# A change to a kernel

A Trainium2 kernel in Tile. Each change is traced through the code before it is run; then its result is given, and at the end why.

## The inputs

From the reference program:

~~~python
D_MODEL = 1024
BATCH = 1
SEQ = 1024
DEPTH = 1
GRID_W = 64
N_HEADS = 8
HEAD_DIM = 64
ATTN_WIDTH = N_HEADS * HEAD_DIM
CONV_WIDTH = D_MODEL // 2
CONV_K = 3
WIN_ROWS_MAX = 8
WIN_COLS = 16
Q_COL_BLOCK = 16
KEY_COL_SPAN = 32
D_FF = 4 * D_MODEL
EPS = 1e-6
NEG_INF = -1e30
PROJ_SPLITS = [ATTN_WIDTH, ATTN_WIDTH, ATTN_WIDTH, CONV_WIDTH, CONV_WIDTH, CONV_WIDTH, D_MODEL]
PROJ_WIDTH = 3 * ATTN_WIDTH + 3 * CONV_WIDTH + 2 * D_MODEL
kernel_name = "hybrid_natten2d_shortconv_gated_encoder"
_drawn_inputs = setup_inputs
def setup_inputs(seed: int = 0) -> dict:
    key = jax.random.key(seed)
    ks = jax.random.split(key, 16)
    f32 = jnp.float32
    def nrm(k, shape, scale):
        return jax.random.normal(k, shape, f32) * scale
    return {
        "x": nrm(ks[0], (BATCH, SEQ, D_MODEL), 1.0),
        "norm1_g": 1.0 + nrm(ks[1], (DEPTH, D_MODEL), 0.02),
        "w_in": nrm(ks[2], (DEPTH, D_MODEL, PROJ_WIDTH), D_MODEL ** -0.5),
        "q_norm_g": 1.0 + nrm(ks[3], (DEPTH, HEAD_DIM), 0.02),
        "k_norm_g": 1.0 + nrm(ks[4], (DEPTH, HEAD_DIM), 0.02),
        "rpb": nrm(ks[5], (DEPTH, N_HEADS, 2 * WIN_ROWS_MAX - 1, 2 * WIN_COLS - 1), 0.5),
        "conv_w": nrm(ks[6], (DEPTH, CONV_K, CONV_WIDTH), CONV_K ** -0.5),
        "w_attn_branch": nrm(ks[7], (DEPTH, ATTN_WIDTH, D_MODEL), ATTN_WIDTH ** -0.5),
        "w_conv_branch": nrm(ks[8], (DEPTH, CONV_WIDTH, D_MODEL), CONV_WIDTH ** -0.5),
        "w_o": nrm(ks[9], (DEPTH, D_MODEL, D_MODEL), D_MODEL ** -0.5),
        "norm2_g": 1.0 + nrm(ks[10], (DEPTH, D_MODEL), 0.02),
        "w_mlp_in": nrm(ks[11], (DEPTH, D_MODEL, D_FF), D_MODEL ** -0.5),
        "w_mlp_out": nrm(ks[12], (DEPTH, D_FF, D_MODEL), D_FF ** -0.5),
    }
def setup_inputs(seed=0):
    import zlib
    import numpy as np
    out = dict(_drawn_inputs(seed))
    spreads = {}
    factors = {'norm1_g': 2.842, 'q_norm_g': 22.906, 'k_norm_g': 28.354, 'norm2_g': 12.19, 'rpb': 34.065}
    for name, (base, spread) in spreads.items():
        noise = np.random.default_rng([zlib.crc32(name.encode()), seed]).standard_normal(out[name].shape)
        drawn = base * np.exp(spread * noise) if base else spread * noise
        out[name] = __import__('jax').numpy.asarray(drawn.astype(out[name].dtype))
    for name, factor in factors.items():
        out[name] = (out[name] * factor).astype(out[name].dtype)
    return out
~~~

## The kernel

This version passes the check below.

~~~python
from contextlib import ExitStack
from itertools import islice
import numpy as np
import concourse.bass as bass
import concourse.tile as tile
from concourse import mybir
from concourse.bass_isa import ReduceOp
from concourse._compat import with_exitstack
F32 = mybir.dt.float32
F16 = mybir.dt.float16
I32 = mybir.dt.int32
AF = mybir.ActivationFunctionType
OP = mybir.AluOpType
AX = mybir.AxisListType.X
D = 1024
S = 1024
H = 8
HD = 64
FF = 4096
EPS = 1e-6
NEG = -1e30
EXP = 0x7F800000
def plan():
    def block(w, groups, per=2, tiles=8, first=0):
        return [(w, first + k, per, groups) for k in range(0, tiles, per)]
    p = [(("V", j), block("w_in", [(1024 + 256 * j, 256)], 4)) for j in range(2)]
    p += [(("Q", 0), block("w_in", [(0, 512)])), (("K", 0), block("w_in", [(512, 512)]))]
    p += [(("C", j), block("w_in", [(c + 128 * j, 128) for c in (2048, 2560, 1536)])) for j in range(4)]
    for j in range(4):
        p.append((("G", j), block("w_in", [(3072 + 256 * j, 256), (4096 + 256 * j, 256)])))
        p += [((k, j), block(w, [(256 * j, 256)], 4, 4)) for k, w in (("A", "w_a"), ("B", "w_b"))]
    p += [(("O", j), block("w_o", [(512 * j, 512)])) for j in range(2)]
    for j in range(9):
        if j < 8:
            p.append((("1", j), block("w_1", [(512 * j, 512)])))
        if j > 0:
            p.append((("2", j - 1), block("w_2", [(0, 1024)], 1, 4, 4 * (j - 1))))
    return p
@with_exitstack
def encoder_block(ctx: ExitStack, tc: tile.TileContext, x, weights, g1, gq, gk, rel, masks, conv_w, g2, out):
    nc = tc.nc
    V, A, G, T, SP = nc.vector, nc.scalar, nc.gpsimd, nc.tensor, nc.sync
    base = ctx.enter_context(tc.tile_pool(name="base", bufs=1))
    rawp = ctx.enter_context(tc.tile_pool(name="rawp", bufs=5))
    wsp = ctx.enter_context(tc.tile_pool(name="wsp", bufs=2))
    psum = ctx.enter_context(tc.tile_pool(name="psum", bufs=2, space=bass.MemoryType.PSUM))
    ctx.enter_context(tc.manual_schedule())
    def bank(tag):
        return psum.tile([128, 512], F32, name="ps_" + tag, tag=tag)
    def bank16(tag):
        return psum.tile([128, 1024], F16, name="ps16_" + tag, tag=tag)
    ring, rc = ["d", "s", "o", "t"], [0]
    def anybank():
        rc[0] += 1
        return bank(ring[rc[0] % 4])
    sc = base.tile([128, 512], F32, name="sc")
    sci = sc.bitcast(I32)
    area = {"keep": [0, 0, 128], "prep": [128, 128, 224], "tmp": [224, 224, 512]}
    def cols_of(kind, n):
        a = area[kind]
        if a[1] + n > a[2]:
            assert kind != "keep"
            a[1] = a[0]
        a[1] += n
        return slice(a[1] - n, a[1])
    def keep(n=1):
        return cols_of("keep", n)
    def tmp(n=1):
        return cols_of("tmp", n)
    def at(c, i, n=1):
        return slice(c.start + i, c.start + i + n)
    def mul(a, b, out=None):
        out = out or tmp(a.stop - a.start)
        V.tensor_tensor(sc[:, out], sc[:, a], sc[:, b], op=OP.mult)
        return out
    def pow2(mx, top, s, inv, floor=True):
        if floor:
            V.tensor_scalar(sc[:, mx], sc[:, mx], 1e-30, None, op0=OP.max)
            yield
        V.tensor_scalar(sci[:, inv], sci[:, mx], EXP, None, op0=OP.bitwise_and)
        yield
        V.tensor_scalar(sci[:, s], sci[:, inv], -1.0, float((254 + top) << 23), op0=OP.mult, op1=OP.add)
        V.tensor_scalar(sci[:, inv], sci[:, inv], 1.0, float(-top * (1 << 23)), op0=OP.mult, op1=OP.add)
        yield
    fg, bg = [], []
    def advance(g):
        try:
            next(g)
            return True
        except StopIteration:
            return False
    def step(n=1):
        for _ in range(n):
            for g in list(fg):
                if not advance(g):
                    fg.remove(g)
    def tick(n=1):
        for _ in range(n):
            while bg and not advance(bg[0]):
                bg.pop(0)
    def drain():
        while fg:
            step()
    def flush():
        while bg:
            tick()
            step()
    late = []
    def unit(mms, post=None, steps=0, ticks=0):
        for ps, l, r, a, b in mms:
            T.matmul(ps, l, r, start=a, stop=b)
        settle()
        if post:
            late.append(post)
        for i in range(max(steps, ticks)):
            if i < steps:
                step()
            if i < ticks:
                tick()
    def settle():
        while late:
            late.pop(0)()
    wpool = {"ws": wsp}
    loads, loaded, done, vhome = [], [0], [0], []
    def load_upto(n):
        while loaded[0] < min(n, len(loads)):
            ch, p, o = loads[loaded[0]]
            loaded[0] += 1
            t = rawp.tile([128, 1024], F32, name="raw")
            m = ch.widths[p][0] * ch.widths[p][1]
            SP.dma_start(t[:, :m], bass.AP(tensor=weights.tensor, offset=weights.offset + o, ap=[[m, 128], [1, m]]))
            ch.raw.append(t)
    class Chunk:
        def __init__(self, widths, tag="ws", rows=None, half=None):
            self.tag, self.rows, self.widths = tag, rows, widths
            self.raw, self.ready, self.half = [], rows is None, half
        def prep(self):
            n = len(self.widths)
            nk = sum(k for k, _ in self.widths)
            rm, a, b, s = (cols_of("prep", i) for i in (nk, 1, 1, 1))
            self.inv = keep()
            o = 0
            for p, (k, w) in enumerate(self.widths):
                V.tensor_reduce(sc[:, at(rm, o, k)], self.raw[p][:, :k * w].rearrange("p (k w) -> p k w", k=k),
                                axis=AX, op=OP.max, apply_absolute_value=True)
                o += k
                yield
            if self.rows is not None:
                while not self.ready:
                    yield
                mul(rm, self.rows, rm)
                yield
            V.tensor_reduce(sc[:, a], sc[:, rm], axis=AX, op=OP.max)
            G.partition_all_reduce(sc[:, b], sc[:, a], 128, ReduceOp.max)
            yield
            yield from pow2(b, 14, s, self.inv)
            if self.rows is not None:
                V.tensor_scalar(sc[:, rm], sc[:, self.rows], sc[:, s], None, op0=OP.mult)
                yield
            tot = sum(k * w for k, w in self.widths)
            if self.half is not None:
                if not self.half:
                    vhome.append(wsp.tile([128, 2, 2, tot], F16, name="w16_v", tag="ws"))
                self.parts = vhome[0][:, self.half]
            else:
                self.parts = wpool[self.tag].tile([128, 2, tot], F16, name="w16_" + self.tag, tag=self.tag)
            f = o = 0
            todo = []
            for p, (k, w) in enumerate(self.widths):
                if self.rows is None:
                    todo.append((p, [(0, k * w, s.start)], f))
                else:
                    todo.append((p, [(i * w, w, rm.start + o + i) for i in range(k)], f))
                f += k * w
                o += k
            prev = None
            for it in todo + [None]:
                if prev:
                    p, parts, f = prev
                    for o, m, c in parts:
                        V.scalar_tensor_tensor(self.parts[:, 1, f + o:f + o + m], self.raw[p][:, o:o + m],
                                               sc[:, c:c + 1], self.parts[:, 0, f + o:f + o + m],
                                               op0=OP.mult, op1=OP.subtract)
                    done[0] += 1
                    load_upto(done[0] + 5)
                if it:
                    p, parts, f = it
                    for o, m, c in parts:
                        A.activation(self.parts[:, 0, f + o:f + o + m], self.raw[p][:, o:o + m], AF.Copy,
                                     scale=sc[:, c:c + 1])
                prev = it
                yield
    def push(*chunks):
        for ch in chunks:
            bg.append(ch.prep())
    rowsA, rowsB, rowsM = keep(4), keep(4), keep(8)
    rowsH = [keep(4) for _ in range(8)]
    rows = {"A": lambda j: rowsA, "B": lambda j: rowsB, "O": lambda j: rowsM, "2": lambda j: rowsH[j]}
    chunks, offset = {}, 0
    for (kind, j), pieces in plan():
        ch = chunks[kind, j] = Chunk([(nk, sum(n for _, n in cs)) for _, _, nk, cs in pieces],
                                     {"A": "wa", "B": "wb"}.get(kind, "ws"),
                                     rows[kind](j) if kind in rows else None, j if kind == "V" else None)
        for p, (k, w) in enumerate(ch.widths):
            loads.append((ch, p, offset))
            offset += 128 * k * w
    cV, cConv, cG, cA, cB, cO, c1, c2 = ([chunks[k, j] for j in range(n)] for k, n in
                                         (("V", 2), ("C", 4), ("G", 4), ("A", 4), ("B", 4), ("O", 2), ("1", 8),
                                          ("2", 8)))
    cQ, cK = chunks["Q", 0], chunks["K", 0]
    pqk, pln = ExitStack(), ExitStack()
    wqk = pqk.enter_context(tc.tile_pool(name="pqk", bufs=2, side="right"))
    w1p = pln.enter_context(tc.tile_pool(name="pln", bufs=2, side="right"))
    xt = {}
    def load_x(b):
        xt[b] = w1p.tile([128, D], F32, name="xt", bufs=3)
        SP.dma_start(xt[b], x[b * 128:(b + 1) * 128, :])
    def bcast(dst, src, n):
        SP.dma_start(dst, bass.AP(tensor=src.tensor, offset=src.offset, ap=[[0, 128], [1, n]]))
    gt = w1p.tile([128, D], F32, name="gt", bufs=1)
    gqk = base.tile([128, 2, HD], F32, name="gqk")
    cw = base.tile([128, 4, 3], F32, name="cw")
    mk = base.tile([128, 2, 384], F32, name="mk")
    load_x(0)
    bcast(gt, g1, D)
    load_upto(2)
    load_x(1)
    load_upto(4)
    load_x(2)
    bcast(gqk[:, 0], gq, HD)
    bcast(gqk[:, 1], gk, HD)
    load_upto(5)
    SP.dma_start(cw, conv_w)
    SP.dma_start(mk, masks)
    idi = w1p.tile([128, 128], I32, name="idi", bufs=1)
    ident = base.tile([128, 128], F16, name="ident")
    G.iota(idi, pattern=[[1, 128]], base=0, channel_multiplier=-1)
    V.tensor_scalar(ident, idi, 0.0, None, op0=OP.is_equal)
    UT = base.tile([128, 2, 8, S], F16, name="uT", tag="U")
    QD = base.tile([128, 4, 2, 2, S], F16, name="qD", tag="Q")
    KD = base.tile([128, 8, S], F16, name="kD", tag="K")
    VT = base.tile([128, 8, 2, 512], F16, name="vT", tag="V")
    def gain(g, top, s, inv):
        m = tmp()
        V.tensor_reduce(sc[:, m], g, axis=AX, op=OP.max, apply_absolute_value=True)
        yield
        V.tensor_scalar(sc[:, m], sc[:, m], 2.0 ** -20, None, op0=OP.max)
        yield
        yield from pow2(m, top, s, inv, floor=False)
    def rstd(ss, n, y):
        k = ss.stop - ss.start
        v, q = tmp(k), tmp(k)
        V.tensor_scalar(sc[:, v], sc[:, ss], 1.0 / n, EPS, op0=OP.mult, op1=OP.add)
        A.activation(sc[:, q], sc[:, v], AF.Sqrt)
        yield
        V.reciprocal(sc[:, y], sc[:, q])
        yield
        V.scalar_tensor_tensor(sc[:, q], sc[:, y], -0.5, sc[:, y], op0=OP.mult, op1=OP.mult)
        yield
        mul(q, v, q)
        yield
        V.scalar_tensor_tensor(sc[:, y], sc[:, q], 1.5, sc[:, y], op0=OP.add, op1=OP.mult)
        yield
    def ln_vec(pool, xin, g, s, res, eng):
        us = pool.tile([128, D], F32, name="us")
        ss, y = tmp(), tmp()
        A.activation(us, xin, AF.Square, accum_out=sc[:, ss])
        yield
        yield from rstd(ss, D, y)
        mul(y, s, y)
        yield
        V.scalar_tensor_tensor(us, xin, sc[:, y], g, op0=OP.mult, op1=OP.mult)
        u16 = pool.tile([128, 2, D], F16, name="u16")
        A.activation(u16[:, 0], us, AF.Copy)
        yield
        eng.tensor_tensor(u16[:, 1], us, u16[:, 0], op=OP.subtract)
        res.append(u16)
    def ln_trans(u16, b, dst):
        for s in range(2):
            pt = bank16("t")
            for k in range(8):
                T.transpose(pt[:, k * 128:(k + 1) * 128], u16[:, s, k * 128:(k + 1) * 128], ident)
            o = dst[:, s, :, b * 128:(b + 1) * 128]
            i = pt.rearrange("p (k t) -> p k t", k=8)
            if s == 0:
                A.activation(o, i, AF.Copy)
            else:
                V.tensor_copy(o, i)
    PASSES = ((0, 0), (0, 1), (1, 0))
    def group(ps, pairs):
        return [(ps, l, r, i == 0, i == len(pairs) - 1) for i, (l, r) in enumerate(pairs)]
    def tok_mms(ps, act, b, ch, nk, w, c, n=512):
        return group(ps, [(act(sa, k)[:, b * 128:(b + 1) * 128], ch.parts[:, sw, k * w + c:k * w + c + n])
                          for k in range(nk) for sa, sw in PASSES])
    def ch_mms(ps, act, half, ch, nk, w, c):
        return group(ps, [(ch.parts[:, sw, k * w + c:k * w + c + 128], act(sa, k)[:, half * 512:half * 512 + 512])
                          for k in range(nk) for sw, sa in PASSES])
    actU = lambda s, k: UT[:, s, k]
    su, isu = keep(), keep()
    sgq, isgq, sgk, isgk = (keep() for _ in range(4))
    u16 = [[] for _ in range(8)]
    fg.append(gain(gt, 9, su, isu))
    fg.append(ln_vec(w1p, xt[0], gt, su, u16[0], G))
    step(5)
    push(cV[0])
    while fg:
        step(1)
        tick(1)
    fg.append(ln_vec(w1p, xt[1], gt, su, u16[1], G))
    ln_trans(u16[0][0], 0, UT)
    while bg:
        tick()
        step()
    drain()
    load_x(3)
    push(cV[1])
    fg.append(gain(gqk[:, 0], 11, sgq, isgq))
    fg.append(gain(gqk[:, 1], 11, sgk, isgk))
    def v_unit(b, j, steps, ticks):
        ps = bank("ds"[j])
        def post():
            hi, lo = (VT[:, b, s, 256 * j:256 * j + 256] for s in range(2))
            A.activation(hi, ps[:, :256], AF.Copy, scale=2.0 ** -20)
            V.scalar_tensor_tensor(lo, ps[:, :256], 2.0 ** -20, hi, op0=OP.mult, op1=OP.subtract)
        unit(tok_mms(ps[:, :256], actU, b, cV[j], 8, 256, 0, 256), post, steps, ticks)
    for b in range(8):
        if b + 2 < 8:
            fg.append(ln_vec(w1p, xt[b + 2], gt, su, u16[b + 2], G))
        v_unit(b, 0, 5, 4)
        if b == 1:
            flush()
            push(cQ)
            v_unit(0, 1, 2, 1)
        if b + 1 < 8:
            while not u16[b + 1]:
                step()
            ln_trans(u16[b + 1][0], b + 1, UT)
        if b >= 1:
            v_unit(b, 1, 5, 2)
        if b + 4 < 8:
            load_x(b + 4)
    drain()
    flush()
    pln.close()
    base2 = ctx.enter_context(tc.tile_pool(name="base2", bufs=1))
    BT = base2.tile([128, 2, 4, S], F16, name="bT", tag="B")
    pbias = ExitStack()
    wbias = pbias.enter_context(tc.tile_pool(name="pbias", bufs=2))
    cneg, cinv = keep(), keep()
    mul(isgq, isgk, cneg)
    mul(sgq, sgk, cinv)
    V.tensor_scalar(sc[:, cneg], sc[:, cneg], -0.125, None, op0=OP.mult)
    V.tensor_scalar(sc[:, cinv], sc[:, cinv], 8.0, None, op0=OP.mult)
    def bias_load(p):
        t = wbias.tile([128, 2, 3, 128], F32, name="bias")
        for r in range(16):
            o = (15 - r) * 8
            SP.dma_start(t[8 * r:8 * r + 8], rel[:, 2 * p:2 * p + 2, :, o:o + 128])
        m = wbias.tile([128, 2, 384], F32, name="biasm")
        return t, m
    def bias_make(t, m, e):
        te = t[:, e].rearrange("p b k -> p (b k)")
        V.scalar_tensor_tensor(te, te, sc[:, cinv], mk[:, 0], op0=OP.mult, op1=OP.add)
        G.tensor_tensor(m[:, e], te, mk[:, 1], op=OP.add)
    bias = {0: bias_load(0)}
    def qk_vec(ps, inv, g, sg, kind, res):
        qs = wqk.tile([128, 512], F32, name="qs", bufs=2)
        sq = wqk.tile([128, 512], F32, name="sq", bufs=1)
        A.activation(qs, ps, AF.Copy, scale=sc[:, inv])
        A.activation(sq, qs, AF.Square)
        yield
        ss, y = tmp(8), tmp(8)
        V.tensor_reduce(sc[:, ss], sq.rearrange("p (h d) -> p h d", h=8), axis=AX, op=OP.add)
        yield
        yield from rstd(ss, HD, y)
        V.tensor_scalar(sc[:, y], sc[:, y], sc[:, sg], None, op0=OP.mult)
        yield
        q3 = qs.rearrange("p (h d) -> p h d", h=8)
        V.tensor_tensor(q3, q3, sc[:, y][:, :, None].to_broadcast([128, 8, HD]), op=OP.mult)
        yield
        V.tensor_tensor(q3, q3, g[:, None, :].to_broadcast([128, 8, HD]), op=OP.mult)
        if kind == "q":
            t = wqk.tile([128, 2, 8, HD], F16, name="q16")
            hi, lo = t[:, 0], t[:, 1]
        else:
            t = wqk.tile([128, 8, 2, HD], F16, name="k16")
            hi, lo = t[:, :, 0], t[:, :, 1]
        A.activation(hi, q3, AF.Copy)
        yield
        V.tensor_tensor(lo, q3, hi, op=OP.subtract)
        res.append(t)
    def q_trans(t, b):
        pt = bank16("t")
        p4 = pt.rearrange("p (a s t) -> p a s t", a=4, s=2)
        for a in range(4):
            for s in range(2):
                T.transpose(p4[:, a, s], t[:, s, 2 * a:2 * a + 2].rearrange("p h d -> p (h d)"), ident)
        tok = slice(b * 128, (b + 1) * 128)
        def post():
            A.activation(QD[0:64, :, 0, :, tok], p4[0:64], AF.Copy)
            V.tensor_copy(QD[64:128, :, 1, :, tok], p4[64:128])
        late.append(post)
    def k_trans(t, b):
        pt = bank16("t")
        for h in range(8):
            T.transpose(pt[:, h * 128:(h + 1) * 128], t[:, h].rearrange("p s d -> p (s d)"), ident)
        late.append(lambda: A.activation(KD[:, :, b * 128:(b + 1) * 128],
                                         pt.rearrange("p (h t) -> p h t", h=8), AF.Copy))
    def dup():
        for a in range(4):
            SP.dma_start(QD[64:128, a, 0], QD[0:64, a, 0])
            SP.dma_start(QD[0:64, a, 1], QD[64:128, a, 1])
    q16 = {}
    todo = [("q", b) for b in range(8)] + [("k", b) for b in range(8)]
    def finish_qk(n):
        kind, b = todo[n]
        while not q16[n]:
            step()
        (q_trans if kind == "q" else k_trans)(q16.pop(n)[0], b)
    iqk = {}
    for n, (kind, b) in enumerate(todo):
        ch = cQ if kind == "q" else cK
        if b == 0:
            iqk[kind] = mul(isu, ch.inv, keep())
            push(cK if kind == "q" else cConv[0])
        ps = bank("do"[n % 2])
        q16[n] = []
        def post(ps=ps, kind=kind, n=n):
            fg.append(qk_vec(ps, iqk[kind], gqk[:, 0 if kind == "q" else 1], sgq if kind == "q" else sgk,
                             kind, q16[n]))
        unit(tok_mms(ps, actU, b, ch, 8, 512, 0), post, 6, 3)
        if n >= 3:
            finish_qk(n - 3)
        if n == 11:
            dup()
        if n in (5, 6):
            bias_make(*bias[0], n - 5)
        if b == 7:
            flush()
    settle()
    conv_ready = {}
    def conv_start(j):
        ch = cConv[j]
        ch.iv = mul(isu, ch.inv, keep())
        ch.cwj = cols_of("prep", 3)
        V.tensor_scalar(sc[:, ch.cwj], cw[:, j], sc[:, ch.iv], None, op0=OP.mult)
    conv_start(0)
    first = [bank("o"), bank("o")]
    for half in range(2):
        unit(ch_mms(first[half], actU, half, cConv[0], 8, 384, 0), None, 8, 0)
        finish_qk(13 + half)
    while not q16[15]:
        step()
    settle()
    finish_qk(15)
    settle()
    drain()
    pqk.close()
    p2 = ExitStack()
    w2p = p2.enter_context(tc.tile_pool(name="p2", bufs=2))
    def perm(t, half=None):
        v = t.rearrange("p (r b c) -> p b r c", r=16, b=8)
        return v if half is None else v[:, 4 * half:4 * half + 4]
    def conv_post(j, g, half, ps, d):
        ch = cConv[j]
        p3 = ps.rearrange("p (b r c) -> p b r c", b=4, r=16)
        if g == 0:
            if half == 0:
                d["z"] = w2p.tile([128, S + 2], F32, name="z", bufs=1)
                G.memset(d["z"][:, 0:1], 0.0)
                G.memset(d["z"][:, S + 1:S + 2], 0.0)
            A.activation(perm(d["z"][:, 1:S + 1], half), p3, AF.Copy, scale=sc[:, ch.iv])
            return
        if g == 1:
            zn = perm(d["z"][:, 1:S + 1], half)
            V.tensor_tensor(zn, p3, zn, op=OP.mult)
            if half == 1:
                d["cv"] = w2p.tile([128, S], F32, name="cv", bufs=1)
                conv_tail.append(conv_taps(ch, d))
            return
        while not d.get("taps"):
            yield
        cv = d["cv"]
        V.tensor_tensor(perm(cv, half), p3, perm(cv, half), op=OP.mult)
        if half == 1:
            conv_tail.append(conv_split(j, cv))
    def conv_taps(ch, d):
        z, cv, c = d["z"], d["cv"], ch.cwj
        A.activation(cv, z[:, 0:S], AF.Copy, scale=sc[:, at(c, 0)])
        yield
        for k in (1, 2):
            for o in (0, 512):
                t = w2p.tile([128, 512], F32, name="tap", bufs=1)
                G.tensor_scalar(t, z[:, k + o:k + o + 512], sc[:, at(c, k)], 1.0, op0=OP.mult, op1=OP.mult)
                G.tensor_tensor(cv[:, o:o + 512], cv[:, o:o + 512], t, op=OP.add)
                yield
        d["taps"] = True
    def conv_split(j, cv):
        ch = cConv[j]
        m, s, inv = tmp(), tmp(), tmp()
        V.tensor_reduce(sc[:, m], cv, axis=AX, op=OP.max, apply_absolute_value=True)
        yield
        yield from pow2(m, 14, s, inv)
        mul(inv, ch.iv, at(rowsB, j))
        G.tensor_scalar(cv, cv, sc[:, s], 1.0, op0=OP.mult, op1=OP.mult)
        yield
        bh, bl = (BT[:, w, j].rearrange("p (b r c) -> p b r c", b=8, r=16) for w in range(2))
        A.activation(bh, perm(cv), AF.Copy)
        yield
        G.tensor_tensor(bl, perm(cv), bh, op=OP.subtract)
    def conv_mms(first):
        for j in range(4):
            if j:
                flush()
                conv_start(j)
            push(cConv[j + 1] if j < 3 else cG[0])
            d = {}
            for g in range(3):
                for half in range(2):
                    if j == 0 and g == 0:
                        ps = first[half]
                    else:
                        ps = bank("d")
                        yield from ch_mms(ps, actU, half, cConv[j], 8, 384, 128 * g)
                    conv_q.append(conv_post(j, g, half, ps, d))
    conv_q, conv_live, conv_tail = [], [], []
    def conv_step(n):
        conv_live.extend(conv_q)
        conv_q.clear()
        while conv_live and not advance(conv_live[0]):
            conv_live.pop(0)
        for _ in range(n):
            if conv_tail and not advance(conv_tail[0]):
                conv_tail.pop(0)
    steps = [(p, i, e) for p in range(4) for i in range(8) for e in range(2)]
    N = len(steps)
    st, obank = {}, {}
    def rng(i):
        lo, hi = max(i - 1, 0), min(i + 1, 7)
        return lo, hi - lo + 1
    def at_qk(s):
        p, i, e = steps[s]
        lo, nb = rng(i)
        ps = bank("s")
        for w in range(2):
            T.matmul(ps[:, :nb * 128], QD[:, p, e, w, i * 128:(i + 1) * 128],
                     KD[:, 2 * p + e, lo * 128:(lo + nb) * 128], start=w == 0, stop=w == 1)
        st[s] = {"ps": ps, "n": nb * 128}
    def at_max(s):
        p, i, e = steps[s]
        d = st[s]
        t, m = bias[p]
        if 0 < i < 7:
            bm = m[:, e]
        else:
            bm = (t[:, e, 1:3] if i == 0 else t[:, e, 0:2]).rearrange("p b k -> p (b k)")
        z = d["z"] = w2p.tile([128, 384], F32, name="sz", bufs=3)
        d["mx"] = tmp()
        V.tensor_tensor_reduce(z[:, :d["n"]], d["ps"][:, :d["n"]], bm, sc[:, cneg], 3.0e38, OP.add, OP.min,
                               accum_out=sc[:, d["mx"]])
    def at_exp(s):
        d = st[s]
        d["sm"] = tmp()
        z = d["z"][:, :d["n"]]
        A.activation(z, z, AF.Exp, scale=-1.0, bias=sc[:, d["mx"]], accum_out=sc[:, d["sm"]])
    def at_recip(s):
        d = st[s]
        d["r"] = tmp()
        V.reciprocal(sc[:, d["r"]], sc[:, d["sm"]])
    def at_hi(s):
        d = st[s]
        n = d["n"]
        V.tensor_scalar(sc[:, d["r"]], sc[:, d["r"]], 2.0 ** 14, None, op0=OP.mult)
        d["P"] = w2p.tile([128, 2, 384], F16, name="P16", bufs=3)
        A.activation(d["P"][:, 0, :n], d["z"][:, :n], AF.Copy, scale=sc[:, d["r"]])
    def at_lo(s):
        d = st[s]
        n, P = d["n"], d["P"]
        V.scalar_tensor_tensor(P[:, 1, :n], d["z"][:, :n], sc[:, d["r"]], P[:, 0, :n],
                               op0=OP.mult, op1=OP.subtract)
    def at_trans(s):
        d = st[s]
        nb = d["n"] // 128
        pt = d["pt"] = bank16("t")
        for w in range(2):
            for k in range(nb):
                o = (w * nb + k) * 128
                T.transpose(pt[:, o:o + 128], d["P"][:, w, k * 128:(k + 1) * 128], ident)
    def at_evac(s):
        d = st[s]
        nb = d["n"] // 128
        PT = d["PT"] = w2p.tile([128, 2, 3, 128], F16, name="PT", bufs=4)
        A.activation(PT[:, :, :nb].rearrange("p s k t -> p s (k t)"),
                     d["pt"][:, :2 * nb * 128].rearrange("p (s k) -> p s k", s=2), AF.Copy)
    def at_pv(s):
        p, i, _ = steps[s]
        lo, nb = rng(i)
        if i % 4 == 0:
            obank[p] = bank("o")
        O = obank[p]
        seq = [(k, sp, sv) for k in range(nb) for sp, sv in PASSES]
        for n, (k, sp, sv) in enumerate(seq):
            for e in range(2):
                hd = (2 * p + e) * HD
                T.matmul(O[64 * e:64 * e + 64, (i % 4) * 128:(i % 4 + 1) * 128],
                         VT[:, lo + k, sv, hd:hd + HD], st[s + e]["PT"][:, sp, k],
                         start=n == 0, stop=n == len(seq) - 1)
        for e in range(2):
            del st[s + e]
    def at_out(s):
        p, i, _ = steps[s]
        if i % 4 == 3:
            O = obank[p]
            half = slice((i // 4) * 512, (i // 4 + 1) * 512)
            hi, lo_ = QD[:, p, 0, 0, half], QD[:, p, 0, 1, half]
            A.activation(hi, O, AF.Copy, scale=2.0 ** -14)
            V.scalar_tensor_tensor(lo_, O, 2.0 ** -14, hi, op0=OP.mult, op1=OP.subtract)
    conv = conv_mms(first)
    def emit(n):
        for ps, l, r, a, b in islice(conv, n):
            T.matmul(ps, l, r, start=a, stop=b)
    for k in range(N + 9):
        p, w = k // 16, k % 16
        if p < 3 and w == 3:
            bias[p + 1] = bias_load(p + 1)
        if p < 3 and w in (9, 11):
            bias_make(*bias[p + 1], (w - 9) // 2)
        ok = lambda d: 0 <= k - d < N
        if ok(0):
            at_qk(k)
        emit(4)
        if ok(2):
            at_recip(k - 2)
        if ok(3):
            at_lo(k - 3)
        if ok(5):
            at_evac(k - 5)
        if ok(2):
            at_hi(k - 2)
        if ok(1):
            at_max(k - 1)
        conv_step(2)
        tick(1)
        if ok(1):
            at_exp(k - 1)
        tick(1)
        if ok(4):
            at_trans(k - 4)
        emit(3 if k % 2 else 4)
        if k % 2 == 1 and ok(7):
            at_pv(k - 7)
        if k % 2 == 0 and ok(8):
            at_out(k - 8)
    emit(1000)
    while conv_live or conv_tail or conv_q:
        conv_step(1)
    flush()
    for k in range(4):
        V.tensor_scalar(sc[:, at(rowsA, k)], sc[:, cV[k // 2].inv], sc[:, isu], 2.0 ** 20, op0=OP.mult, op1=OP.mult)
    for ch in cA + cB:
        ch.ready = True
    p2.close()
    pbias.close()
    p3 = ExitStack()
    wpool["wa"] = wpool["wb"] = p3.enter_context(tc.tile_pool(name="wab", bufs=2))
    w3p = p3.enter_context(tc.tile_pool(name="p3", bufs=2))
    M = (base.tile([128, 8, S], F16, name="mH", tag="K"), base.tile([128, 8, S], F16, name="mL", tag="V"))
    push(cA[0], cB[0])
    actA = lambda s, k: QD[:, k, 0, s]
    actB = lambda s, k: BT[:, s, k]
    invG = {}
    def m_split(n, m, s):
        A.activation(M[0][:, n], m, AF.Copy, scale=sc[:, s])
        yield
        V.scalar_tensor_tensor(M[1][:, n], m, sc[:, s], M[0][:, n], op0=OP.mult, op1=OP.subtract)
    def m_done(n, m):
        mx, s = tmp(), tmp()
        V.tensor_reduce(sc[:, mx], m, axis=AX, op=OP.max, apply_absolute_value=True)
        yield
        yield from pow2(mx, 14, s, at(rowsM, n))
        yield from m_split(n, m, s)
    def gate_units(n, sg, post):
        j, cc = n // 2, (n % 2) * 128
        for g in range(2):
            for half in range(2):
                ps = anybank()
                def fin(ps=ps, g=g, half=half):
                    t = sg[g, half] = w3p.tile([128, 512], F32, name=f"sg{g}")
                    A.activation(t, ps, AF.Sigmoid, scale=sc[:, invG[j]])
                    post(g, half, t)
                unit(ch_mms(ps, actU, half, cG[j], 8, 512, 256 * g + cc), fin, 3, 3)
    def branch_units(n, post):
        j, cc = n // 2, (n % 2) * 128
        for g, act, ch in ((0, actA, cA[j]), (1, actB, cB[j])):
            for half in range(2):
                ps = anybank()
                unit(ch_mms(ps, act, half, ch, 4, 256, cc),
                     lambda ps=ps, g=g, half=half, ch=ch: post(g, half, ps, sc[:, ch.inv]), 2, 1)
    for n in range(8):
        j = n // 2
        if n % 2 == 0:
            if n:
                flush()
            invG[j] = mul(isu, cG[j].inv, keep())
        if n % 2 == 0 and 0 < n < 6 or n == 1:
            push(cG[j + 1], cA[j + 1], cB[j + 1])
        sg, y, mt = {}, {}, []
        def add(half, t, sg=sg, mt=mt):
            if not mt:
                mt.append(w3p.tile([128, S], F32, name="m", bufs=1))
            m = mt[0]
            V.tensor_tensor(m[:, half * 512:half * 512 + 512], sg[0, half], t, op=OP.add)
        if n < 7:
            gate_units(n, sg, lambda g, half, t: None)
            if n == 0:
                flush()
            def post(g, half, ps, iv, sg=sg, add=add):
                t = sg[g, half]
                V.scalar_tensor_tensor(t, ps, iv, t, op0=OP.mult, op1=OP.mult)
                if g == 1:
                    add(half, t)
            branch_units(n, post)
            late.append(lambda n=n, mt=mt: fg.append(m_done(n, mt[0])))
        else:
            flush()
            push(cO[0])
            tick(4)
            def post(g, half, ps, iv, y=y):
                y[g, half] = w3p.tile([128, 512], F32, name=f"y{g}")
                A.activation(y[g, half], ps, AF.Copy, scale=iv)
            branch_units(n, post)
            X1 = base.tile([128, 8, D], F32, name="x1", tag="Q")
            for b in range(8):
                SP.dma_start(X1[:, b], x[b * 128:(b + 1) * 128, :])
            settle()
            drain()
            s7 = tmp()
            def bound():
                mm, m2, mx = tmp(4), tmp(2), tmp()
                for g in range(2):
                    for half in range(2):
                        V.tensor_reduce(sc[:, at(mm, 2 * half + g)], y[g, half], axis=AX, op=OP.max,
                                        apply_absolute_value=True)
                yield
                V.tensor_tensor(sc[:, m2], sc[:, mm.start:mm.start + 4:2], sc[:, mm.start + 1:mm.start + 4:2],
                                op=OP.add)
                V.tensor_reduce(sc[:, mx], sc[:, m2], axis=AX, op=OP.max)
                yield from pow2(mx, 14, s7, at(rowsM, 7))
                for ch in cO:
                    ch.ready = True
            fg.append(bound())
            def post7(g, half, t, add=add):
                V.tensor_tensor(t, t, y[g, half], op=OP.mult)
                if g == 1:
                    add(half, t)
            gate_units(n, sg, post7)
            settle()
            fg.append(m_split(n, mt[0], s7))
    drain()
    flush()
    p3.close()
    p4 = ExitStack()
    w4p = p4.enter_context(tc.tile_pool(name="p4", bufs=2))
    g2t = w4p.tile([128, D], F32, name="g2t", bufs=1)
    bcast(g2t, g2, D)
    su2, isu2 = keep(), keep()
    fg.append(gain(g2t, 9, su2, isu2))
    U2 = base.tile([128, 2, 8, S], F16, name="u2T", tag="U")
    actM = lambda s, k: M[s][:, k]
    actU2 = lambda s, k: U2[:, s, k]
    push(cO[1])
    v16 = [[] for _ in range(8)]
    def proj(b, half, post=None):
        ps = anybank()
        def fin():
            o = X1[:, b, 512 * half:512 * half + 512]
            V.scalar_tensor_tensor(o, ps, sc[:, cO[half].inv], o, op0=OP.mult, op1=OP.add)
            if half:
                fg.append(ln_vec(w4p, X1[:, b], g2t, su2, v16[b], V))
        unit(tok_mms(ps, actM, b, cO[half], 8, 512, 0), fin, 6, 3)
    def trans2(b):
        while not v16[b]:
            step()
        ln_trans(v16[b][0], b, U2)
    for b in range(8):
        proj(b, 0)
    flush()
    push(c1[0])
    for b in range(8):
        proj(b, 1)
        if b >= 3:
            trans2(b - 3)
    flush()
    settle()
    Ht = {}
    def h_done(c, n, hh, r, mx, cc):
        s, inv, s2 = tmp(), tmp(), tmp()
        V.tensor_tensor(sc[:, at(mx, 0)], sc[:, at(mx, 0)], sc[:, at(mx, 1)], op=OP.max)
        yield
        yield from pow2(at(mx, 0), 6, s, inv)
        A.activation(hh[:, 0, n], r, AF.Square, scale=sc[:, s])
        mul(s, s, s2)
        mul(cc, inv, inv)
        yield
        mul(inv, inv, at(rowsH[c], n))
        V.scalar_tensor_tensor(r, r, sc[:, s2], r, op0=OP.mult, op1=OP.mult)
        yield
        V.tensor_tensor(hh[:, 1, n], r, hh[:, 0, n], op=OP.subtract)
    def mlp_in(c):
        ch = c1[c]
        cc = mul(isu2, ch.inv, keep())
        hh = (base if c % 3 < 2 else base2).tile([128, 2, 4, S], F16, name="hT", tag=("K", "V", "B")[c % 3])
        Ht[c] = hh
        for q in range(2):
            ns = (2 * q, 2 * q + 1)
            r = {}
            mx = {n: tmp(2) for n in ns}
            for half in range(2):
                for n in ns:
                    ps = anybank()
                    def post(n=n, half=half, ps=ps, r=r, mx=mx):
                        if not half:
                            r[n] = w4p.tile([128, S], F32, name="r", bufs=4)
                        V.tensor_scalar(r[n][:, half * 512:half * 512 + 512], ps, 0.0, None, op0=OP.max, op1=OP.max,
                                        accum_out=sc[:, at(mx[n], half)])
                        if half:
                            fg.append(h_done(c, n, hh, r[n], mx[n], cc))
                    unit(ch_mms(ps, actU2, half, ch, 8, 512, 128 * n), post, 5, 3)
                    if c == 0 and q == 0 and half == 0:
                        trans2(5 + n)
                        if n == 1:
                            trans2(7)
    def mlp_out(c, last=False):
        ch = c2[c]
        hh = Ht.pop(c)
        actH = lambda s, k: hh[:, s, k]
        for b in range(8):
            for half in range(2):
                ps = anybank()
                def post(b=b, half=half, ps=ps):
                    o = X1[:, b, half * 512:half * 512 + 512]
                    V.scalar_tensor_tensor(o, ps, sc[:, ch.inv], o, op0=OP.mult, op1=OP.add)
                    if last:
                        SP.dma_start(out[b * 128:(b + 1) * 128, half * 512:half * 512 + 512], o)
                unit(tok_mms(ps, actH, b, ch, 4, 1024, 512 * half), post, 2, 2)
    def finished(c):
        settle()
        drain()
        c2[c].ready = True
    push(c1[1])
    mlp_in(0)
    flush()
    for c in range(1, 8):
        finished(c - 1)
        push(c2[c - 1])
        mlp_in(c)
        flush()
        if c == 7:
            finished(7)
        push(c1[c + 1] if c < 7 else c2[7])
        mlp_out(c - 1)
        flush()
    mlp_out(7, True)
    settle()
    p4.close()
def _masks():
    r = np.arange(16)[:, None, None, None, None]
    c = np.arange(8)[None, :, None, None, None]
    bb = np.arange(3)[None, None, :, None, None]
    kr = np.arange(16)[None, None, None, :, None]
    kc = np.arange(8)[None, None, None, None, :]
    start = np.clip(r - 4, 0, 8)
    row = (kr >= start) & (kr < start + 8)
    rel = 8 * bb + kc - c
    colm = (rel >= 0) & (rel <= 15)
    full = (16, 8, 3, 16, 8)
    row, colm = (np.broadcast_to(a, full).reshape(128, 384) for a in (row, colm))
    return np.stack([np.where(a, 0.0, NEG) for a in (row, colm)], 1).astype(np.float32)
def kernel(x, norm1_g, w_in, q_norm_g, k_norm_g, rpb, conv_w, w_attn_branch, w_conv_branch, w_o,
           norm2_g, w_mlp_in, w_mlp_out):
    import concourse.bacc as bacc
    from concourse.bass_utils import run_bass_kernel_spmd
    a = {k: np.asarray(v) for k, v in dict(
        x=x, g1=norm1_g, w_in=w_in, gq=q_norm_g, gk=k_norm_g, conv_w=conv_w, w_a=w_attn_branch,
        w_b=w_conv_branch, w_o=w_o, g2=norm2_g, w_1=w_mlp_in, w_2=w_mlp_out).items()}
    x0 = a["x"][0]
    arrays = {"x": x0.reshape(16, 8, 8, D).transpose(1, 0, 2, 3).reshape(S, D)}
    arrays["weights"] = np.concatenate([
        np.concatenate([a[w][0][128 * k0:128 * (k0 + nk), c:c + n].reshape(nk, 128, n) for c, n in cs], 2)
        .transpose(1, 0, 2).reshape(-1) for _, pieces in plan() for w, k0, nk, cs in pieces])
    for k in ("g1", "gq", "gk", "g2"):
        arrays[k] = a[k][0]
    pad = np.zeros((H, 31, 31), np.float32)
    pad[:, 8:23] = np.asarray(rpb)[0]
    rel = np.empty((8, H, 3, 31, 8), np.float32)
    for c in range(8):
        for bb in range(3):
            o = 8 * bb - c + 7
            rel[c, :, bb] = pad[:, :, o:o + 8]
    arrays["rel"] = rel.reshape(8, H, 3, 248)
    arrays["masks"] = _masks()
    arrays["conv_w"] = a["conv_w"][0].reshape(3, 4, 128).transpose(2, 1, 0)
    arrays = {"in_" + k: np.ascontiguousarray(v) for k, v in arrays.items()}
    nc = bacc.Bacc("TRN2", target_bir_lowering=False, num_devices=1)
    args = {k[3:]: nc.dram_tensor(k, v.shape, mybir.dt.from_np(v.dtype), kind="ExternalInput").ap()
            for k, v in arrays.items()}
    args["out"] = nc.dram_tensor("out_y", (S, D), F32, kind="ExternalOutput").ap()
    with tile.TileContext(nc) as tc:
        encoder_block(tc, **args)
    r = run_bass_kernel_spmd(nc, [arrays], core_ids=[0])
    y = r.results[0]["out_y"].reshape(8, 16, 8, D).transpose(1, 0, 2, 3)
    return np.ascontiguousarray(y).reshape(1, S, D)
~~~

## The check

Each version is built for the chip and then run in the instruction-level simulator with its race detector on. The run must end, and the outputs must be finite and agree with the reference within bounds. A version can fail by a data race, a semaphore race, a deadlock, NaN or inf, wrong values, a read of memory that it has not written, or a refusal by the build. The simulator fills memory that was never written with NaN and refuses most reads of bytes that still belong to an earlier tile. Tile gives a tile its slot at its first write; tiles of one tag take their slots in the order in which the code first writes them, while other ready work may be reordered; a deadlock over slots is found when the kernel is built.

## Change 1, to the kernel above

~~~diff
--- before.py
+++ after.py
@@ -221,8 +221,14 @@
     gqk = base.tile([128, 2, HD], F32, name="gqk")
     cw = base.tile([128, 4, 3], F32, name="cw")
     mk = base.tile([128, 2, 384], F32, name="mk")
+    warm = tmp()
+    V.memset(sc[:, warm], 1.0)
+    A.activation(sc[:, warm], sc[:, warm], AF.Sqrt)
+    grow = w1p.tile([1, D], F32, name="grow", tag="us")
+    gcol = w1p.tile([128, 8], F32, name="gcol", bufs=1)
     load_x(0)
-    bcast(gt, g1, D)
+    SP.dma_start(grow, bass.AP(tensor=g1.tensor, offset=g1.offset, ap=[[D, 1], [1, D]]))
+    SP.dma_start(gcol, bass.AP(tensor=g1.tensor, offset=g1.offset, ap=[[8, 128], [1, 8]]))
     load_upto(2)
     load_x(1)
     load_upto(4)
@@ -236,13 +242,17 @@
     ident = base.tile([128, 128], F16, name="ident")
     G.iota(idi, pattern=[[1, 128]], base=0, channel_multiplier=-1)
     V.tensor_scalar(ident, idi, 0.0, None, op0=OP.is_equal)
+    G.partition_broadcast(gt, grow, 128)
     UT = base.tile([128, 2, 8, S], F16, name="uT", tag="U")
     QD = base.tile([128, 4, 2, 2, S], F16, name="qD", tag="Q")
     KD = base.tile([128, 8, S], F16, name="kD", tag="K")
     VT = base.tile([128, 8, 2, 512], F16, name="vT", tag="V")
-    def gain(g, top, s, inv):
+    def gain(g, top, s, inv, across=False):
         m = tmp()
         V.tensor_reduce(sc[:, m], g, axis=AX, op=OP.max, apply_absolute_value=True)
+        if across:
+            m, a = tmp(), m
+            G.partition_all_reduce(sc[:, m], sc[:, a], 128, ReduceOp.max)
         yield
         V.tensor_scalar(sc[:, m], sc[:, m], 2.0 ** -20, None, op0=OP.max)
         yield
@@ -261,7 +271,7 @@
         yield
         V.scalar_tensor_tensor(sc[:, y], sc[:, q], 1.5, sc[:, y], op0=OP.add, op1=OP.mult)
         yield
-    def ln_vec(pool, xin, g, s, res, eng):
+    def ln_vec(pool, xin, g, s, res, eng, bufs=3):
         us = pool.tile([128, D], F32, name="us")
         ss, y = tmp(), tmp()
         A.activation(us, xin, AF.Square, accum_out=sc[:, ss])
@@ -270,7 +280,7 @@
         mul(y, s, y)
         yield
         V.scalar_tensor_tensor(us, xin, sc[:, y], g, op0=OP.mult, op1=OP.mult)
-        u16 = pool.tile([128, 2, D], F16, name="u16")
+        u16 = pool.tile([128, 2, D], F16, name="u16", bufs=bufs)
         A.activation(u16[:, 0], us, AF.Copy)
         yield
         eng.tensor_tensor(u16[:, 1], us, u16[:, 0], op=OP.subtract)
@@ -299,19 +309,20 @@
     su, isu = keep(), keep()
     sgq, isgq, sgk, isgk = (keep() for _ in range(4))
     u16 = [[] for _ in range(8)]
-    fg.append(gain(gt, 9, su, isu))
-    fg.append(ln_vec(w1p, xt[0], gt, su, u16[0], G))
-    step(5)
+    def start_ln(b):
+        fg.append(ln_vec(w1p, xt[b], gt, su, u16[b], G))
+    start_ln(0)
+    fg.append(gain(gcol, 9, su, isu, True))
+    step(2)
     push(cV[0])
-    while fg:
-        step(1)
-        tick(1)
-    fg.append(ln_vec(w1p, xt[1], gt, su, u16[1], G))
+    tick()
+    while not u16[0]:
+        step()
+    start_ln(1)
     ln_trans(u16[0][0], 0, UT)
     while bg:
         tick()
         step()
-    drain()
     load_x(3)
     push(cV[1])
     fg.append(gain(gqk[:, 0], 11, sgq, isgq))
@@ -324,8 +335,8 @@
             V.scalar_tensor_tensor(lo, ps[:, :256], 2.0 ** -20, hi, op0=OP.mult, op1=OP.subtract)
         unit(tok_mms(ps[:, :256], actU, b, cV[j], 8, 256, 0, 256), post, steps, ticks)
     for b in range(8):
-        if b + 2 < 8:
-            fg.append(ln_vec(w1p, xt[b + 2], gt, su, u16[b + 2], G))
+        if b == 0:
+            start_ln(2)
         v_unit(b, 0, 5, 4)
         if b == 1:
             flush()
@@ -335,10 +346,12 @@
             while not u16[b + 1]:
                 step()
             ln_trans(u16[b + 1][0], b + 1, UT)
+            if b + 3 < 8:
+                start_ln(b + 3)
+                if b + 4 < 8:
+                    load_x(b + 4)
         if b >= 1:
             v_unit(b, 1, 5, 2)
-        if b + 4 < 8:
-            load_x(b + 4)
     drain()
     flush()
     pln.close()
@@ -776,7 +789,7 @@
             o = X1[:, b, 512 * half:512 * half + 512]
             V.scalar_tensor_tensor(o, ps, sc[:, cO[half].inv], o, op0=OP.mult, op1=OP.add)
             if half:
-                fg.append(ln_vec(w4p, X1[:, b], g2t, su2, v16[b], V))
+                fg.append(ln_vec(w4p, X1[:, b], g2t, su2, v16[b], V, 2))
         unit(tok_mms(ps, actM, b, cO[half], 8, 512, 0), fin, 6, 3)
     def trans2(b):
         while not v16[b]:
~~~

### Trace

1. The hunks in diff order, without judgement.
   - Loads: `warm` is one `tmp` column, written by `V.memset` and by an in-place Sqrt. `grow` [1, 1024] F32 shares tag `us`, and `gcol` [128, 8] F32 has one slot. Two `SP.dma_start` replace `bcast(gt, g1, D)`.
   - `G.partition_broadcast(gt, grow, 128)` now writes `gt`.
   - `gain` gets `across`, with one more `tmp` column and a Pool all-reduce.
   - `ln_vec` gets `bufs=3` for tag `u16`. The call in `proj` passes 2.
   - Startup: LN 0 is queued before `gain`; there is one `tick()`; `while not u16[0]` replaces `while fg`; a `drain()` goes.
   - V loop: `start_ln(b + 3)` and `load_x(b + 4)` sit after the transpose of block b+1.

2. Warm-up. `tmp` is defined earlier, so the name exists. The column is 224. The memset writes it before ACT reads it, and the ACT output is the same [128, 1] column at the same element positions. Nothing later reads the result: each `tmp` column is written before its use. Both engines may access SBUF, and 1.0 under Sqrt is finite.

3. Indices of the new loads. `grow` reads offsets 0..1023 of `g1` on one partition. `gcol` reads 8p..8p+7, and p=127 ends at 1023. Both cover the vector exactly once and stay in bounds. The destinations [1, 1024] and [128, 8] match in shape.

4. Is `gt` written before its first read? The broadcast is emitted after the `grow` DMA and before any step. The first reader is `V.scalar_tensor_tensor(us, xin, sc[:, y], g, ...)`, at the eighth advance of LN 0. It is a Vector read of a tile written by Pool, a tracked cross-engine dependency. The operands are SBUF only, which Pool may access, and partition-axis work is what GPSIMD is for. How the builder takes `partition_broadcast` is not printed. Its argument form (out, in, channels) parallels the existing `partition_all_reduce`, and no printed line contradicts it. The Pool instruction after it in program order is the all-reduce on `sc`, which does not read `gt`, so the stale read between Q7 cores that the Trainium skill (GPSIMD Engine Reference) warns of does not arise here.

5. Tag `us` has two slots. First writes come in the order `grow`, us(0), us(1). `grow` takes one slot and us(0) the other. us(1) needs `grow` released, and its only reader, the broadcast, is emitted before us(0). No cycle forms. `grow` is smaller than the tag's 4096 bytes.

6. `m, a = tmp(), m`: the right side is evaluated first, so `a` is the reduced column and `m` the new one. The all-reduce reads `a` and writes all of `m`. The absolute maximum over 8 columns and then over 128 partitions equals the maximum over 1024 values that `gt` gave on every partition, so `su` and `isu` keep their values.

7. Does LN 0 read `su` before it is written, now that it stands first in `fg`? Advances of `ln_vec`: 1 Square, 2 mean and Sqrt, 3 reciprocal, 4 and 5 the correction product, 6 y, 7 `mul(y, s, y)`, 8 `us` and the high half, 9 the low half and append. Advances of `gain`: 1 reduces, 2 floor, 3 exponent mask, 4 writes `s` and `inv`, 5 ends. Each step advances both. After `step(2)` both stand at 2. `su` is emitted in step 4 and read in step 7, so it is written first.

8. Chunk V0. `tick()` emits only its first reduction; the raw tile is loaded by `load_upto(2)`. The remaining advances are the second reduction, the all-reduce, three in `pow2`, three in the split loop, then the end. `while bg` thus makes 9 trips, each with one step. LN 1 needs exactly 9 advances, so `u16[1]` is filled. Even if it were not, `while not u16[b + 1]` would wait for it, so the removed `drain()` takes no needed order with it. `parts` of V0 is complete before `v_unit(0, 0, ...)`.

9. Slots of `xt` (three).
   - `load_x(3)` reuses block 0, whose last reads were emitted in LN 0, already finished.
   - b=0: LN 2 is queued; block 1 is transposed; `start_ln(3)` uses the loaded `xt[3]`; `load_x(4)` reuses block 1, whose LN is finished.
   - b=1: LN 2 goes from 5 advances to its end within `v_unit(1, 0, 5, 4)`; `flush()` ends V1 before `v_unit(0, 1, 2, 1)`; block 2 is transposed; `start_ln(4)`; `load_x(5)` reuses block 2.
   - b=3: `start_ln(6)` uses the tile loaded at b=2; `load_x(7)` reuses block 4, already finished.
   - b=4: `start_ln(7)` and no load. b=5 and b=6 start nothing; b=7 makes no transpose.
   All eight LNs are started once, and every `xt[b + 3]` exists when it is named.

10. Could three `us` tiles be live? `start_ln(b + 3)` follows completion of LN b+1, so only b+2 and b+3 are active: two tiles for two slots. At b=0, LN 2 may run beside LN 1, again two. For `u16`, flush at b=1 may finish LN 3 before block 2 is transposed, giving two tiles, 2 and 3, in three slots. Block 4's first write follows the transpose of block 2. No slot waits on a reader that is emitted later.

11. Order on the transposed side: `v_unit(b, 0)` reads UT block b, written by `ln_trans` in trip b-1, and block 0 before the loop. The PSUM tags keep their order: `ln_trans` evacuates tag `t` immediately, and the `d` and `s` posts are settled by the next unit.

12. Space while `pln` is open. Base: U, Q, K and V give 32768+32768+16384+16384 = 98304; `sc` 2048, `gqk` 512, `cw` 64 padded, `mk` 3072, `ident` 256; sum 104256. `rawp` is 20480 and `wsp` 32768, giving 157504. `pqk` is 4096+2048+4096+4096 = 14336, giving 171840. `pln` is `xt` 12288, `gt` 4096, `idi` 512, `us` 8192, `u16` 12288, `gcol` 32 = 37408. The total is 209248. The Trainium skill (SBUF) gives 224 KiB less 16 KiB, about 208 KiB, so about 3,600 bytes remain. Cross-check in the attention phase: 157504 + `base2` 16384 + `pbias` 12288 + `p2` (4128+4096+2048+4608+4608+6144 = 25632) = 211808, which is already higher and is untouched. The sum fits.

13. `tmp` rotation: the start shifts by two columns. A ring of 288 columns holds nine QK blocks of 32 columns, and a block retires within a few units. `s7` in the gate phase sees only a handful of allocations before its use. The `keep` area gains nothing. In `p4` the explicit 2 equals the pool's default, so that phase is unchanged.

14. Weighing. No fault was found. The riskiest new access is LN 0's read of `su`, queued ahead of its producer; it closes because `pow2` writes `s` in step 4 and `mul(y, s, y)` comes in step 7. What remains is the unseen builder handling of `partition_broadcast` and the margin of about 3,600 bytes. The forecast is a pass.

Verdict before the run: it passes the check (chance of passing: 88 in 100).

### Result

The version passed the check.

## Why change 1 passed

A near version deadlocked:

~~~text
DeadlockException: Deadlock detected!
Tile xt_262 (needed by I-263, InstDMACopy from kernel.py::217) is waiting for a slot of tag 'xt' (without tag= or offset=, a tile's tag is its name) of pool 'pln' (bufs=3); all of that tag's slots are held by xt_184, xt_186, xt_98.
Tile us_293 (needed by I-294, InstActivation from kernel.py::277) is waiting for a slot of tag 'us' (without tag= or offset=, a tile's tag is its name) of pool 'pln' (bufs=2); all of that tag's slots are held by us_215, us_217.
If the tiles on a line above must be live at the same time, raise bufs= for their tag or give some of them another tag.
  line 920, in kernel: with tile.TileContext(nc) as tc:
~~~

From that version to this one:

~~~diff
--- before.py
+++ after.py
@@ -336,9 +336,6 @@
         unit(tok_mms(ps[:, :256], actU, b, cV[j], 8, 256, 0, 256), post, steps, ticks)
     for b in range(8):
-        for n in ([2, 3] if b == 0 else [b + 3]):
-            if n < 8:
-                start_ln(n)
-                if n + 1 < 8 and n > 2:
-                    load_x(n + 1)
+        if b == 0:
+            start_ln(2)
         v_unit(b, 0, 5, 4)
         if b == 1:
@@ -350,4 +347,8 @@
                 step()
             ln_trans(u16[b + 1][0], b + 1, UT)
+            if b + 3 < 8:
+                start_ln(b + 3)
+                if b + 4 < 8:
+                    load_x(b + 4)
         if b >= 1:
             v_unit(b, 1, 5, 2)
~~~

The weak point is the order in which LN blocks start against the slots of tags `us` (2) and `xt` (3). Here `start_ln(b + 3)` and `load_x(b + 4)` stand below `while not u16[b + 1]`, and inside the loop only `start_ln(2)` precedes the first `v_unit`. So LN b+1 has emitted its last use of `us` and `xt` before a third live `us` tile or a fourth live `xt` tile is asked for.

The near version started LN 2 and 3 at b=0, and LN 4 plus `load_x(5)` at the top of b=1, when `v_unit(0, 0, 5, 4)` had advanced LN 2 only 5 of its 9 times. The message fits: `us_215` and `us_217` are likely LN 2 and 3, `us_293` LN 4, and `xt_262` block 5 behind blocks 2, 3 and 4.

LN 4's Square on ACT waits for a `us` slot. Its Vector line reading `sc[:, ss]` waits for that Square, and is emitted before LN 2's eighth advance, which last reads `xt` of block 2. LN 2's last ACT read of `us` stands behind the Square too. Neither slot can come free.

The deciding rule is from the message and the code: a slot wait must not stand, on an in-order queue, ahead of the instructions that free that slot. Here `tc.manual_schedule()` makes every engine issue its instructions in the order in which the kernel wrote them, ScalarE and VectorE included. That deadlock was found in the build, so nothing reached a chip.

The trace in hindsight. The forecast was right. Steps 9 and 10 decided it: `xt` reuse follows a finished LN, and "only b+2 and b+3 are active", two tiles for two `us` slots. Recounted: LN takes 9 advances, V0 leaves 9 trips, `su` is emitted in step 4 and read in step 7, and the `pln` phase totals 209248 bytes, leaving about 3,600. Step 5 has one false clause: `grow` is not smaller than the tag's 4096 bytes, since 1024 F32 values take exactly 4096 bytes on its partition; the slot size and the sum in step 12 stand. Step 10 is loose in two places: by step 8's count LN 1 is finished before LN 2 is queued, and `flush()` at b=1 leaves LN 3 at 7 advances, which the two steps of `v_unit(0, 1, 2, 1)` complete; its slot counts hold. Step 14 named the `su` read as riskiest, while the near run shows slot order to be the tighter place. Step 4 rested partly on a guess about the argument form of `partition_broadcast`; the pass settles that for build and simulator, and the margin of about 3,600 bytes for the build.

To carry over. When a change moves the start of a pipelined block or its load, count for each rotating tag how many tiles are unfinished in emission order at that point, and check that the last uses of the tile being displaced are emitted before the new first write on the same in-order queues.
